# A change to a kernel

A Trainium2 kernel in raw Bass. Each change is traced through the code before it is run; then its result is given, and at the end why.

## The inputs

From the reference program:

~~~python
D_MODEL = 1024
BATCH = 1
SEQ = 512
DEPTH = 2
MLA_HEADS = 8
MLA_Q_LORA = 256
MLA_KV_LORA = 128
MLA_NOPE = 64
MLA_ROPE = 32
MLA_V = 64
MLA_WIDTH = MLA_HEADS * MLA_V
DIFF_HEADS = 4
DIFF_HEAD_DIM = 64
DIFF_WIDTH = DIFF_HEADS * 2 * DIFF_HEAD_DIM
DIFF_ROT = DIFF_HEAD_DIM // 4
ROPE_THETA = 500000.0
Q_BLOCK = 128
DEEPNORM_ALPHA = (2 * DEPTH) ** 0.25
DEEPNORM_BETA = (8 * DEPTH) ** -0.25
LN_EPS = 1e-5
RMS_EPS = 1e-6
IN_SPLITS = (MLA_Q_LORA, MLA_KV_LORA, MLA_ROPE, MLA_WIDTH,
             DIFF_WIDTH, DIFF_WIDTH, DIFF_WIDTH, DIFF_WIDTH, 2 * D_MODEL)
IN_COLS = sum(IN_SPLITS)
SSM_WIDTH = 512
SSM_GROUP = 16
SSM_GROUPS = SSM_WIDTH // SSM_GROUP
SSM_STATE = 64
LOG_DT_MIN = math.log(1e-3)
LOG_DT_MAX = math.log(1e-1)
ATTN_HEADS = 8
HEAD_DIM = 64
ATTN_WIDTH = ATTN_HEADS * HEAD_DIM
D_FF = 2816
FFN_RES = 0.5
N_SUB = 3
IN_WIDTH = SSM_WIDTH + 3 * ATTN_WIDTH + ATTN_HEADS + 2 * D_MODEL
_drawn_inputs = setup_inputs
def setup_inputs(seed=0):
    out = dict(first_inputs(seed))
    for name, value in second_inputs(seed + 1).items():
        if name != "x":
            out[name + "_2"] = value
    return out
def setup_inputs(seed=0):
    import zlib
    import numpy as np
    out = dict(_drawn_inputs(seed))
    spreads = {}
    factors = {'g_q': 8.0,
     'w_q_up': 3.417,
     'g_kv': 8.0,
     'w_kv_up': 3.075,
     'diff_lambda': 2.829,
     'g_diff': 8.0,
     'w_branch_a': 3.06,
     'b_merge': 8.0,
     'mod_b_2': 2.9,
     'norm_pre_2': 4.306,
     'norm_post_2': 5.621,
     'ssm_a_re_2': 200.0,
     'ssm_a_im_2': 65.64,
     'ssm_log_dt_2': 80.832,
     'ssm_b_re_2': 118.52,
     'ssm_b_im_2': 114.736,
     'ssm_c_re_2': 126.632,
     'ssm_c_im_2': 125.856}
    for name, (base, spread) in spreads.items():
        noise = np.random.default_rng([zlib.crc32(name.encode()), seed]).standard_normal(out[name].shape)
        drawn = base * np.exp(spread * noise) if base else spread * noise
        out[name] = __import__('jax').numpy.asarray(drawn.astype(out[name].dtype))
    for name, factor in factors.items():
        out[name] = (out[name] * factor).astype(out[name].dtype)
    return out
~~~

## The kernel

This version passes the check below. Parts that the changes do not touch are left out, as marked.

~~~python
import math
import numpy as np
import concourse.bass as bass
from concourse import mybir
from contextlib import ExitStack
F32 = mybir.dt.float32
F32R = mybir.dt.float32r
ALU = mybir.AluOpType
ACT = mybir.ActivationFunctionType
AX = mybir.AxisListType
P = 128
D = 1024
# ... lines 13 to 120 left out
def values(nc, pe, ring, b0, xh, xl, out, after=None):
    banks = [out(t) for t in range(TT)]
    for b in range(4):
# ... lines 124 to 132 left out
        if after is not None:
# ... lines 134 to 153 left out
def first_block(nc, block, mem, consts, own, prev, after, bank, xT, xh, xl, l, w_in, g_q, w_q_up, g_kv, w_kv_up,
# ... lines 155 to 180 left out
    PX = [mem(f"PX{i}", [P, T], F32) for i in range(4)]
# ... lines 182 to 192 left out
    krT, tmp = PX[2], PX[3]
# ... lines 194 to 199 left out
    G1 = [mem(f"G1_{m}", [P, T], F32, over="KTr", skip=8 * T * m) for m in range(NG1)] + [PX[0], PX[2]] * 2
    G2 = [mem(f"G2_{m}", [P, T], F32, over="KTr", skip=8 * T * m + 4 * T) for m in range(NG1)] + [PX[1], PX[3]] * 2
# ... lines 202 to 262 left out
    NCH, NGR = MODC // P, MODC // 512
# ... lines 264 to 269 left out
    before = [max((d for d in range(i) if slot_of[d] is not None and slot_of[d] == slot_of[i]), default=-1) for i in range(NCH)]
    load_at, at = [], 0
    for i in range(NCH):
        if slot_of[i] is None:
# ... lines 274 to 276 left out
        at = max(at, first if before[i] < 0 else chunk_at[before[i]] + 9)
# ... lines 278 to 284 left out
    turned_after = [None if chunk_at[4 * g + 3] is None else chunk_at[4 * g + 3] + 1 for g in range(NGR)]
# ... lines 286 to 290 left out
    if prev is None:
# ... lines 292 to 365 left out
    def free(pe, label):
# ... lines 367 to 369 left out
        elif prev is not None:
# ... lines 371 to 388 left out
    def _(sp):
# ... lines 390 to 403 left out
        def modulation(i):
            slot, first = slot_of[i], i // 4 * 512
            if before[i] >= 0:
                sp.wait_ge(s_mused, chunks_used(before[i]))
# ... lines 408 to 428 left out
        if prev is None:
# ... lines 430 to 433 left out
        for n in range(B_END):
            if n < RING and prev is not None:
                sp.wait_ge(prev.ring.lo_done, prev.end + n - (RING - 1))
            if n == B_QD:
                if prev is not None:
                    sp.wait_ge(prev.s_spread, prev.spreads)
                for i, (ap, a) in enumerate(((g_q, V_GQ), (g_kv, V_GKV), (g_diff, V_GD), (b_merge, V_BM),
                                             (ln_gamma, V_LG), (ln_beta, V_LB), (c, V_C))):
                    k = ap.shape[1] // P
                    row = ap if ap is c else ap[bass.ds(l, 1)]
# ... lines 444 to 446 left out
            if n == 2 * RING:
                if prev is not None:
# ... lines 449 to 461 left out
    def _(pool):
        if prev is None:
# ... lines 464 to 467 left out
        for n in range(B_END):
            if n < RING and prev is not None:
# ... lines 470 to 472 left out
    def _(pe):
# ... lines 474 to 476 left out
        def product(out, n, s, kt, x, x_lo, wait=None, m=P):
            wh, wl = weights(n, s)
            for k in range(kt):
                if wait is not None:
# ... lines 481 to 484 left out
        if prev is None:
# ... lines 486 to 576 left out
        def fill(n):
            kind, m = filler(n)
            x, x_lo, kt = {"ba": (YAh, YAl, 4), "bb": (YBh, YBl, 4)}.get(kind, (xh, xl, KT))
# ... lines 580 to 592 left out
        def scores_a(j):
            p, q, side, h = place(j)
# ... lines 595 to 601 left out
        def attend_a(i, keys):
# ... lines 603 to 609 left out
            for k in keys:
                for side in range(2):
                    h, r = 2 * p + side, slice(side * VH, side * VH + VH)
                    ins = nc.tensor.matmul(out[r, c], VA[:, k, h * VH:(h + 1) * VH], PTr[side][:, k, c],
# ... lines 614 to 618 left out
        for j in range(NA):
# ... lines 620 to 624 left out
            turn_probs(("t", j), PX[j % 4])
# ... lines 626 to 655 left out
        for j in range(ND):
            pe.wait_ge(s_p, NA + j + 1)
            turn_probs(("td", j), PX[2 * (j % 2)])
# ... lines 659 to 728 left out
    def _(act):
# ... lines 730 to 734 left out
        if prev is None:
# ... lines 736 to 785 left out
        def exp_a(j):
# ... lines 787 to 789 left out
            read(nc.scalar.activation(PX[j % 4][:, :], held(("s", j))[:, :], ACT.Exp, bias=nmax[:, 0, j:j + 1],
# ... lines 791 to 798 left out
        for j in range(NA):
            if j + 2 < NA:
                exp_a(j + 2)
            p, q, side, h = place(j)
            keep_turned(("t", j), j, PTr[side][:, :, q * P:(q + 1) * P])
        def exp_d(j):
            for m in range(2):
                act.wait_ge(s_nm, NA + 2 * j + m + 1)
                act.wait_ge(s_tr, NA + max(j - 1, 0))
                read(nc.scalar.activation(PX[2 * (j % 2) + m][:, :], held(("sd", j, m))[:, :], ACT.Exp,
# ... lines 809 to 853 left out
        def hi_next(n):
            if after is not None:
# ... lines 856 to 868 left out
        for m in range(KT):
            act.wait_ge(s_norm, m + 1)
            nc.scalar.activation(xT[:, m, :], xT[:, m, :], ACT.Identity, bias=vcol[:, V_LB + m:V_LB + m + 1]).then_inc(s_final, 1)
            if after is not None:
# ... lines 873 to 877 left out
    def _(dve):
        step = Count(s_dve)
        V = nc.vector
        if prev is None:
# ... lines 882 to 889 left out
        step.done(dve, V.tensor_copy(PX[0][:, 0:4 * DH], held("lam")[:, 0:4 * DH]))
        pl = PX[0][:, 0:4 * DH].rearrange("p (a b d) -> p a b d", a=2, b=2)
# ... lines 892 to 961 left out
        def chunks(n):
            if n <= B_GA + 3 or B_T < n < B_OUT:
                for g in turns.get(n - 1, ()):
# ... lines 965 to 998 left out
        for j in range(NA):
# ... lines 1000 to 1003 left out
            V.tensor_scalar(PX[j % 4][:, :], PX[j % 4][:, :], rinv[:, 0, j:j + 1], None, ALU.mult).then_inc(s_p, 1)
# ... lines 1005 to 1016 left out
        def probs_d(j):
            wait_read(dve, ("sd", j, 1))
            wait_read(dve, ("sd", j, 0))
            a, b = PX[2 * (j % 2)], PX[2 * (j % 2) + 1]
# ... lines 1021 to 1155 left out
        def low_next(m):
            if after is not None:
# ... lines 1158 to 1176 left out
def second_block(nc, mem, consts, ring, bank, xT, xh, xl, l, mod_b, norm_pre,
                 norm_post, ffn_w_in, ffn_w_out, mix_w_in, forget_b, a_re, a_im, log_dt, b_re, b_im,
                 c_re, c_im, ssm_d, glu_w, attn_w_out, mix_w_out, mod_cols):
    ident, mask, ones, eps, u_dram, y_dram, g_dram = consts
# ... lines 1181 to 1206 left out
    PX = macc + sqt
# ... lines 1208 to 1218 left out
    mem.at = big
    QT = mem("QT2", [P, HF // 2, T], F32)
    KTr = mem("KT2", [P, HF // 2, T], F32)
    VT = mem("VT", [P, TT, SW], F32)
    Cr, Ci = mem("Cr", [P, GP, 9, SG], F32), mem("Ci", [P, GP, 9, SG], F32)
    Btr, Bti = mem("Btr", [P, GP, P], F32), mem("Bti", [P, GP, P], F32)
    Mt = mem("Mt", [P, NG, P], F32)
    us = mem("us", [P, 4, CH, NC], F32)
    Kn = mem("Kn", [P, CH, P], F32)
    PWr, PWi = mem("PWr", [P, CH, GP], F32), mem("PWi", [P, CH, GP], F32)
    places = dict(w1=0, w2=1, re=2, ex=3, co=4, s1=5, a=6, b=7, fr=8, fi=9, tx=10, dt=11, em1=11, kf=12, y=12, m2=12,
                  r=13, x=13, cm1=13, k=14, n=14, sh=14, ki=15, yr=15)
    def home(x):
        i = places[x]
        return dict(over="vcol2", skip=64 * i) if i < 8 else dict(over="ones", skip=64 * i)
    small = {x: mem(x, [P, GP], mybir.dt.int32 if x == "ki" else F32, **home(x)) for x in places}
    small.update((x, mem(x, [P, GP], F32)) for x in ("rho", "u_r", "u_i", "v_r", "v_i"))
    ki = small["ki"]
    PW0r, PW0i = (mem(x, [P, CH, GP], F32, over="rstd", skip=1024 + 512 * i) for i, x in enumerate(("PW0r", "PW0i")))
    b1, b2 = (mem(x, [P, GP, SG], F32, over="acc2", skip=1024 * i) for i, x in enumerate(("b1", "b2")))
    mem.at = big
    fwide = mem("fwide", [P, KT, P], F32, over="VT")
    fwh, fwl = mem("fwh", [P, KT, P], F32R, over="Kn"), mem("fwl", [P, KT, P], F32R, over="VT", skip=4 * KT * P)
    half = 4 * GP * NC
    T1r, T1i = mem("T1r", [P, GP, P], F32, over="Mt"), mem("T1i", [P, GP, P], F32, over="Mt", skip=4 * GP * P)
    ct = [mem(f"ct{i}", [P, GP, CH, SG], F32, over=x) for i, x in enumerate(("Btr", "Bti"))]
    ccol = mem("ccol", [P, 2, GP, SG], F32, over="Mt")
    crow = mem("crow", [P, 2, 4, 2, SP_], F32, over="Mt", skip=4096)
    z1, z2 = (mem(x, [P, GP, NC // 2], F32, over="Mt", skip=8192 + i * half // 2) for i, x in enumerate(("z1", "z2")))
    tt_ = [mem(f"tt{i}", [P, GP, P], F32, over="Btr", skip=i * 4 * GP * P) for i in range(2)]
    U = mem("U", [P, NG, NC], F32, over="us")
    Er, Ei = (mem(x, [P, GP, NC], F32, over="th0", skip=i * half) for i, x in enumerate(("Er", "Ei")))
    sa, sb = (mem(x, [P, GP // 2, NC], F32, over="Btr", skip=i * half // 2) for i, x in enumerate(("sa", "sb")))
    Zr, Zi, Xr = (mem(x, [P, GP, NC], F32, over="Btr", skip=(1 + i) * half) for i, x in enumerate(("Zr", "Zi", "Xr")))
    Yc = mem("Yc", [P, NG, NC], F32, over="Btr")
    gt = mem("gt", [P, 4, T], F32, over="Btr")
    ych = mem("ych", [P, 4, CH, NC], F32, over="Bti")
    zh, zl = mem("zh", [P, 4, T], F32R, over="Bti"), mem("zl", [P, 4, T], F32R, over="Btr")
    gtv = gt[:, :, :].rearrange("p t (c s) -> p t s c", s=CH)
    stg = [mem(f"stg{i}", [P, T], F32, over=x) for i, x in enumerate(("Br", "rstd"))]
    gr = [mem(f"gr{i}", [P, T], F32, over="us", skip=4 * T * i) for i in range(4)]
    PTr = [mem(f"PT2{i}", [P, TT, P], F32, over="Kn", skip=i * 16 * P) for i in range(2)]
    oh, ol = mem("oh", [P, 4, T], F32R, over="Cr"), mem("ol", [P, 4, T], F32R, over="Ci")
    MH, ML = mem("MH2", [P, KT, T], F32R, over="QT2"), mem("ML2", [P, KT, T], F32R, over="Mt")
    fl = [mem(f"fl{i}", [P, T], F32, over="acc2", skip=i * 4 * T) for i in range(2)]
    cum = fl[1]
    cum_hl = mem("cum_hl", [P, T], F32R, over="fl0")
    nmax, rsum, rinv = (mem(x, [P, 32], F32, over="PWr", skip=128 * i) for i, x in enumerate(("nm2", "rs2", "ri2")))
    ring = ring.signals(sem)
    evac = [sem(f"evacuated{b}") for b in range(8)]
    names = ("vectors_in", "vectors_turned", "vectors_ready", "c_ready", "modulation", "h_split",
             "square", "square_taken", "y_scaled", "y_square", "y_cross", "sums_taken", "mean_ready", "root_ready", "root_spread",
# ... lines 1271 to 1277 stand in the diff
    s = {x: sem(x) for x in names}
    used, turn = [0] * 8, {}
    def hold(label, b):
        turn[label] = (b, used[b])
        used[b] += 1
    def hold_loop(label, banks, times):
        turn[label] = {b: used[b] for b in banks}
        for b in banks:
            used[b] += times
    hold("vec", 5)
    hold("norm0", 7)
    hold("pre0", 4)
    hold_loop("in0", range(4), FT // 2)
    hold_loop("out0", range(2), KT // 2)
    hold("prow", 5)
    for label, b in (("sq0", 7), ("ysq0", 6), ("ycr0", 5), ("post0", 4), ("pre1", 7)):
        hold(label, b)
    hold("crow_r", 5)
    hold("crow_i", 6)
    for q in ("u", "k", "q"):
        for t in range(4):
            hold((q, t), t)
    hold("f", 4)
    for t in range(4):
        hold(("v", t), t)
    NF = 2 * KT
    NFA = 10
    parts = [(f, range(a, b)) for i in range(0, NF - NFA, 3) for f, cuts in
             zip(range(NFA + i, NFA + i + 3), ((0, 3, 6, 8), (0, 3, 6, 8), (0, 4, 8))) for a, b in zip(cuts, cuts[1:])]
    hold(("g", 0), 0)
    hold(("g", 1), 1)
    for i in range(2):
        hold(("kt", i), 2 + i)
    for i in range(8):
        hold(("bt", i), 4 + i % 4)
    for i in range(2):
        hold(("xr", i), 4 + i)
        hold(("xi", i), 6 + i)
    for f in range(2, NFA):
        hold(("g", f), f % 4)
    NI = HF * TT
    NS = NI // 2
    for f in range(NFA, NF):
        hold(("g", f), 7)
    for j in range(8):
        hold(("t", j), 4)
    for i in range(4):
        hold(("y", i), 5)
    for j in range(NI):
        hold(("s", j), j % 4)
        if j >= 8:
            hold(("t", j), 4 + j % 2)
    for p in range(HF // 2):
        hold(("o", p), 6)
    for m in range(KT):
        for i, x in enumerate(("zv", "zg", "ab")):
            hold((x, m), 3 * (m % 2) + i)
    for m in range(KT):
        hold(("mo", m), m % 4)
    for label, b in (("sq1", 7), ("ysq1", 6), ("ycr1", 5), ("post1", 4), ("pre2", 7)):
        hold(label, b)
    hold_loop("in1", range(4), FT // 2)
# ... lines 1340 to 1347 stand in the diff
    def free(pe, label):
        b, k = turn[label]
        if k:
            pe.wait_ge(evac[b], k)
        return bank[b]
    def held(label):
        return bank[turn[label][0]]
    def read(ins, label):
        return ins.then_inc(evac[turn[label][0]], 1)
    def wait_read(eng, label):
        b, k = turn[label]
        eng.wait_ge(evac[b], k + 1)
    def taken(i, m):
        if i == 1:
            b, k = turn[("mo", m)]
            return evac[b], k + 1
        return evac[m % 2], turn[f"out{i // 2}"][m % 2] + m // 2 + 1
    B_IN = (0, 44 + 32 + 16 + 32 + 8)
    B_OF = (B_IN[0] + 44, B_IN[1] + 44)
    B_U = B_OF[0] + 32
    B_K, B_Q, B_V, B_G = B_U + 4, B_U + 8, B_U + 12, B_U + 16
    B_MG = B_G + NF
    B_MO = B_MG + 2 * KT
    B_END = B_OF[1] + 32
    assert B_MO + 8 == B_IN[1]
    CUT = [0, 6, 12, 17, 22]
    def lay(ap):
        return ap[bass.ds(l, 1)].rearrange("a (k p) c -> p (a k) c", p=P)
    mix, glu, awo, mwo = lay(mix_w_in), lay(glu_w), lay(attn_w_out), lay(mix_w_out)
    fin = [ffn_w_in[bass.ds(l, 1), i].rearrange("a (k p) c -> p (a k) c", p=P) for i in range(2)]
    fout = [ffn_w_out[bass.ds(l, 1), i].rearrange("a (k p) c -> p (a k) c", p=P) for i in range(2)]
    def rows(ap):
        if len(ap.shape) == 3:
            return ap[bass.ds(l, 1)].rearrange("a i (k c) -> (a i k) c", c=P)
        return ap[bass.ds(l, 1)].rearrange("a (k c) -> (a k) c", c=P)
    work = ExitStack()
    block = work.enter_context(nc.Block())
    @block.sync
    def _(sp):
        def parameters():
            sp.dma_start(prow[0:GP, :], a_re[bass.ds(l, 1)].rearrange("a (g h) p -> (a g) (h p)", h=2)).then_inc(s["params_in"], 16)
            sp.dma_start(prow[GP:2 * GP, :], a_im[bass.ds(l, 1)].rearrange("a (g h) p -> (a g) (h p)", h=2)).then_inc(s["params_in"], 16)
            sp.dma_start(ldt[2 * GP:3 * GP, :], log_dt[bass.ds(l, 1)].rearrange("a (g h) -> (a g) h", h=2)).then_inc(s["params_in"], 16)
            for dst, ap in ((Br, b_re), (Bi, b_im)):
                sp.dma_start(dst[:, :, :], ap[bass.ds(l, 1)].rearrange("a (g h) p n -> (h p) (a g) n", h=2)).then_inc(s["params_in"], 16)
            with nc.allow_non_contiguous_dma(reason="eight columns and eight numbers"):
                sp.dma_start(fw[:, :, :], mix[:, :, M_F:M_F + HF]).then_inc(s["params_in"], 16)
            for a in range(4):
                own = ssm_d[bass.ds(l, 1)].rearrange("a (q j h m) -> a q j h m", q=2, j=CH, h=2)[:, a % 2, :, a // 2, :]
                sp.dma_start(dmat[32 * a:32 * a + SG, :, :], own.broadcast_to([SG, CH, SG])).then_inc(s["params_in"], 16)
        def ffn(sub):
            def hidden(i):
                for b in range(4):
                    col = i * (2 * P) + (b // 2 * P + b % 2 * FF)
                    cols = bass.ds(col, P) if not isinstance(i, int) else slice(col, col + P)
                    fetch(sp, ring, i * 4 + (B_IN[sub] + b), b, fin[sub][:, :, cols])
            hidden(0)
            if sub == 0:
                parameters()
            with nc.sync.Fori(1, FT // 2) as i:
                hidden(i)
            with nc.sync.Fori(0, KT) as i:
                for b in range(4):
                    fetch(sp, ring, i * 4 + (B_OF[sub] + b), b, fout[sub][:, CUT[b]:CUT[b + 1], bass.ds(i * P, P)])
        ffn(0)
        def column(n, first, m):
            fetch(sp, ring, n, n % 4, mix[:, :, first + m * P:first + (m + 1) * P])
        def gate(f):
# ... lines 1416 to 1422 stand in the diff
            for v in range(2):
                sp.dma_start(ring.raw[n % 4][:, v * 512:(v + 1) * 512].rearrange("p (k c) -> p k c", k=4),
                             glu[:, :, v * D + m * P:v * D + (m + 1) * P]).then_inc(ring.load[n % 4], 16)
        def column_out(m):
            fetch(sp, ring, B_MO + m, m % 4, mwo[:, :, m * P:(m + 1) * P])
        def merge_block(i):
            if i % 2 == 0:
                glu_block(i // 2)
            else:
                fetch(sp, ring, B_MG + i, (B_MG + i) % 4, awo[:, :, i // 2 * P:(i // 2 + 1) * P])
        for m in range(4):
            column(B_U + m, M_U, m)
        for m in range(4):
            column(B_K + m, M_K, m)
        sp.wait_ge(ring.used, B_U)
        for i, ap in enumerate((c_re, c_im)):
            for d in range(2):
                sp.dma_start(crow[:, i, :, d, :], ap[bass.ds(l, 1)].rearrange("a (t g) m p -> (g m) (a t) p", t=4)).then_inc(s["c_rows"], 16)
        for m in range(4):
            column(B_Q + m, M_Q, m)
        for t in range(4):
            wait_read(sp, ("u", t))
        sp.dma_start(u_dram.rearrange("(t p) c -> p t c", p=P), us[:, :, :, :].rearrange("p t s c -> p t (s c)")).then_inc(s["u_out"], 16)
        for b in range(4):
            fetch(sp, ring, B_V + b, b, mix[:, 2 * b:2 * b + 2, M_V:M_V + SW])
        sp.wait_ge(s["u_out"], 16)
        uv = u_dram.rearrange("(g n) (s c) -> n s g c", n=SG, s=CH)
        for t in range(CH):
            sp.dma_start(U[t * SG:(t + 1) * SG, :, :], uv[:, t, :, :]).then_inc(s["u_in"], 16)
        def taps(*steps):
            for t in steps:
                for a in range(4):
                    to = Mt[t * SG:(t + 1) * SG, :, 0:(CH - t) * SG].rearrange("p (q j h) c -> p q j h c", q=2, h=2)[:, a % 2, :, a // 2, :]
                    sp.dma_start(to, Kn[32 * a:32 * a + SG, :, t * SG:P]).then_inc(s["m_in"], 16)
        for f in range(8):
            gate(f)
        for f in range(2):
            gate_out(f)
            gate(8 + f)
        sp.wait_ge(s["m_cleared"], 1)
        sp.wait_ge(s["skip_added"], 4)
        for i in range(4):
            taps(2 * i, 2 * i + 1)
            gate_out(2 + i)
            gate(10 + i)
        for f in (6, 7):
            gate_out(f)
            gate(8 + f)
        for f in (8, 9):
            gate_out(f)
            merge_block(f - 8)
        gate_out(10)
        merge_block(2)
        wait_read(sp, ("y", 3))
        yv = y_dram.rearrange("(g m) (t c) -> m t g c", m=SG, t=CH)
        for t in range(CH):
            sp.dma_start(yv[:, CH - 1 - t, :, :], Yc[t * SG:(t + 1) * SG, :, :]).then_inc(s["y_out"], 16)
        sp.wait_ge(s["y_out"], 16 * 8)
        sp.dma_start(ych[:, :, :, :].rearrange("p t s c -> p t (s c)"), y_dram.rearrange("(t p) c -> p t c", p=P)).then_inc(s["y_in"], 16)
        gate_out(11)
# ... lines 1483 to 1490 stand in the diff
                    if i < 2 * KT:
                        merge_block(i)
                    else:
                        column_out(i - 2 * KT)
            sp.wait_ge(s["merged"], m - 1)
            for v in range(2):
                sp.dma_start(gr[m % 2 * 2 + v][:, :], g_dram[2 * (KT - 1 - m) + v]).then_inc(s[f"gate_in{m % 2}"], 16)
        for m in range(4, KT):
            column_out(m)
        ffn(1)
    def loads(n, b):
        return n // 4 + (min(max((n - B_MG) // 4 + 1, 0), KT // 2) if b % 2 == 0 else 0)
    @block.gpsimd
    def _(pool):
        for b in range(4):
            split_lo(nc, pool, ring, b, b, BLK)
        def quads(first, end):
            with nc.gpsimd.Fori(0, (end - first) // 4) as i:
                for b in range(4):
                    split_lo(nc, pool, ring, i * 4 + (first + b), b, BLK)
        quads(4, B_G + 4)
        for b in range(2):
            split_lo(nc, pool, ring, B_G + 4 + b, b, BLK)
        pool.wait_ge(s["b_turned"], 8)
        nc.gpsimd.memset(Mt[:, :, :].rearrange("p g c -> p (g c)"), 0.0).then_inc(s["m_cleared"], 1)
        for b in range(2, 4):
            split_lo(nc, pool, ring, B_G + 4 + b, b, BLK)
        quads(B_G + 8, B_END)
    @block.tensor
    def _(pe):
        def weights(n, b):
            pe.wait_ge(ring.lo_done, n + 1)
            return ring.hi[b], ring.lo[b]
        def product(out, n, b, kt, x, x_lo, wait=None, off=0, k0=0, total=None, at=0):
            wh, wl = weights(n, b)
            total = total or kt
            for k in range(kt):
                if wait is not None:
                    pe.wait_ge(wait, at + k0 + k + 1)
                cc = slice(off + k * P, off + k * P + P)
                last = mm3(nc, out, wh[:, cc], wl[:, cc], x[:, k0 + k, :], x_lo[:, k0 + k, :],
                           k0 + k == 0, k0 + k == total - 1)
            return last
        def products(labels, n0, x, x_lo, at, banks=None):
            banks = banks or [free(pe, label) for label in labels]
            order = [(k, b) for k in range(KT - 2) for b in range(4)] + [(k, b) for b in range(4) for k in (KT - 2, KT - 1)]
            for k, b in order:
                if b == 0:
                    pe.wait_ge(s["h_split"], at + k + 1)
                wh, wl = weights(n0 + b, b) if k == 0 else (ring.hi[b], ring.lo[b])
                cc = slice(k * P, k * P + P)
                last = mm3(nc, banks[b], wh[:, cc], wl[:, cc], x[:, k, :], x_lo[:, k, :], k == 0, k == KT - 1)
# ... lines 1543 to 1689 left out
        def scores(g):
            p, q = divmod(g, TT)
            n = (q + 1) * P
            out = [free(pe, ("s", 2 * g + side))[:, 0:n] for side in range(2)]
            for side in range(2):
                r = slice(side * 64, side * 64 + 64)
                nc.tensor.matmul(out[side], QT[r, p, q * P:n], KTr[r, p, 0:n], start=True, stop=False)
            for side in range(2):
                h, r = 2 * p + side, slice(side * 64, side * 64 + H2)
                nc.tensor.matmul(out[side], pick[r, h:h + 1].broadcast_to([H2, P]), cum_hl[r, 0:n], start=False, stop=False)
            for side in range(2):
                nc.tensor.matmul(out[side][:, q * P:n], ident_r[:, :], mask_r[:, :], start=False, stop=True).then_inc(s["scores"], 1)
        def y_product(i):
            if i == 0:
                pe.wait_ge(s["m_in"], 16 * 32)
                pe.wait_ge(s["states"], 4)
# ... lines 1706 to 1713 left out
            last.then_inc(s["chunk_out"], 1)
        def turn_probs(j):
# ... lines 1716 to 1718 left out
            for k in range(q + 1):
                last = nc.tensor.transpose(out[:, k * P:(k + 1) * P], PX[j % 4][:, k * P:(k + 1) * P], ident[:, :])
            last.then_inc(s["turned"], 1)
        def attend(g):
# ... lines 1723 to 1725 left out
            for side in range(2):
                wait_read(pe, ("t", 2 * g + side))
            for k in range(q + 1):
                for side in range(2):
                    h, r = 2 * p + side, slice(side * 64, side * 64 + 64)
                    ins = nc.tensor.matmul(out[r, c], VT[:, k, h * 64:(h + 1) * 64], PTr[side][:, k, :],
# ... lines 1732 to 1763 left out
    def _(act):
        def hi(n, i=None, step=0):
# ... lines 1766 to 1768 left out
            if i is None:
# ... lines 1770 to 1829 left out
                    hi(n + 4 + b)
                act.wait_ge(ring.used, n + 4)
                take_y(2 * sub, m, bank[m % 2]).then_inc(evac[m % 2], 1)
                if sub == 0 and m == 0:
                    act.wait_ge(s["r_ready"], 1)
                    nc.scalar.activation(small["tx"][:, :], small["r"][:, :], ACT.Tanh, scale=0.5).then_inc(s["tanh_r"], 1)
                if sub == 0 and m == 2:
                    act.wait_ge(s["x_ready"], 1)
                    nc.scalar.activation(small["tx"][:, :], small["x"][:, :], ACT.Tanh, scale=0.5).then_inc(s["tanh_x"], 1)
                    act.wait_ge(s["angle_ready"], 1)
                    nc.scalar.activation(small["s1"][:, :], small["yr"][:, :], ACT.Sin).then_inc(s["sines"], 1)
                    nc.scalar.activation(small["sh"][:, :], small["yr"][:, :], ACT.Sin, scale=0.5).then_inc(s["sines"], 1)
                if m == KT - 2:
                    sqrt_table()
            exit_norm(2 * sub)
            hi(b_of + 4 * KT + 3)
        for k in range(KT):
            if k >= 2:
                act.wait_ge(s["square_taken"], k - 1)
            nc.scalar.activation(sqt[k % 2][:, :], xT[:, k, :], ACT.Square).then_inc(s["square"], 1)
        act.wait_ge(s["mean_ready"], 1)
        root(pre_r, "norm0")
        for n in range(4):
            hi(B_IN[0] + n)
        shifts(0)
        ffn(0)
        shifts(1)
        for t in range(4):
            act.wait_ge(ring.used, B_U + t + 1)
            read(nc.scalar.activation(us[:, t, :, :], held(("u", t)).rearrange("p (c s) -> p s c", s=CH), ACT.Copy), ("u", t))
            hi(B_U + 4 + t)
        for q, dst, b0, scale in (("k", KTr, B_K, 1.0), ("q", QT, B_Q, 64 ** -0.5)):
            for t in range(4):
                act.wait_ge(ring.used, b0 + t + 1)
                read(nc.scalar.activation(dst[:, t, :], held((q, t)), ACT.Copy, scale=scale), (q, t))
                hi(b0 + 4 + t)
        act.wait_ge(s["f_logits"], 1)
        act.wait_ge(s["params_in"], 16 * 10)
        nc.scalar.activation(fl[1][:, :], held("f")[:, :], ACT.Identity, bias=fb[:, :]).then_inc(s["f_biased"], 1)
        read(nc.scalar.activation(fl[0][:, :], held("f")[:, :], ACT.Abs, bias=fb[:, :]), "f")
        wait_read(act, "f")
        nc.scalar.activation(fl[0][:, :], fl[0][:, :], ACT.Exp, scale=-1.0).then_inc(s["f_exp"], 1)
        act.wait_ge(s["f_exp"], 1)
        nc.scalar.activation(fl[0][:, :], fl[0][:, :], ACT.Ln, bias=ones[:, 3, 0:1]).then_inc(s["f_log"], 1)
        for t in range(3):
            hi(B_G + t)
        for t in range(4):
            act.wait_ge(ring.used, B_V + 4)
            read(nc.scalar.activation(VT[:, t, :], held(("v", t)), ACT.Copy), ("v", t))
            if t == 0:
                hi(B_G + 3)
        def gate(f):
# ... lines 1882 to 1891 stand in the diff
        gate(0)
        gate(1)
        for i in range(2):
            act.wait_ge(s["k_taps"], i + 1)
            read(nc.scalar.activation(Kn[:, 4 * i:4 * i + 4, :].rearrange("p j c -> p (j c)"), held(("kt", i)), ACT.Copy), ("kt", i))
        act.wait_ge(s["b_powers"], 2)
        for i in range(8):
            act.wait_ge(s["b_turned"], i + 1)
            dst = (Btr, Bti)[i // 4]
            read(nc.scalar.activation(dst[:, i % 4 * 4:i % 4 * 4 + 4, :].rearrange("p g c -> p (g c)"), held(("bt", i)), ACT.Copy), ("bt", i))
        for f in range(2, NFA):
            gate(f)
        def take_chunk(i):
            act.wait_ge(s["chunk_out"], i + 1)
            read(nc.scalar.activation(Yc[:, 16 * (i // 2):16 * (i // 2) + 16, :].rearrange("p (g h) c -> p h g c", h=2)[:, i % 2], held(("y", i)).rearrange("p (g c) -> p g c", g=8), ACT.Copy), ("y", i))
        def gelu(j):
            t, what = divmod(j - 18, 2)
            if what == 0 and 0 <= t < 4:
                act.wait_ge(s["y_in"], 16)
                nc.scalar.activation(gtv[:, t, :, :], ych[:, t, :, :], ACT.Square).then_inc(s["gelu_square"], 1)
            if what == 0 and 0 <= t - 1 < 4:
                act.wait_ge(s["gelu_arg"], t)
                nc.scalar.activation(gt[:, t - 1, :], gt[:, t - 1, :], ACT.Tanh, scale=math.sqrt(2 / math.pi)).then_inc(s["gelu_tanh"], 1)
        def exps(j):
# ... lines 1916 to 1921 stand in the diff
        def keep_pair(p):
            act.wait_ge(s["attended"], 2 * p + 2)
            nc.scalar.activation(oh[:, p, :], held(("o", p)), ACT.Copy).then_inc(s["o_high"], 1)
        for j in range(4):
            exps(j)
# ... lines 1927 to 1932 stand in the diff
            if side:
                g = j // 2
# ... lines 1935 to 1942 stand in the diff
                if KT - 1 in ks:
                    gate(f)
            gelu(j)
        keep_pair(HF // 2 - 1)
        for m in range(KT):
            n = B_MG + 2 * m
            act.wait_ge(ring.used, n + 1)
            if m >= 2:
                act.wait_ge(s["merged"], m - 1)
            read(nc.scalar.activation(PX[m % 2][:, :], held(("zg", m)), ACT.Tanh, scale=0.5), ("zg", m))
            hi(n + 4)
            hi(n + 5)
        for m in range(KT):
            act.wait_ge(ring.used, B_MO + m + 1)
            read(take_y(1, m, held(("mo", m))), ("mo", m))
            if m < KT - 1:
                hi(B_MO + 4 + m)
            if m == 0:
                sqrt_table()
        exit_norm(1)
        hi(B_MO + 4 + KT - 1)
        shifts(2)
        ffn(1)
    @block.vector
    def _(dve):
        step = Count(s["dve_step"])
        V, S = nc.vector, small
        def tt(out, a, b, op):
            step.done(dve, V.tensor_tensor(out, a, b, op))
        def ts(out, a, x, op0, y=None, op1=None):
            ins = V.tensor_scalar(out, a, x, None, op0) if op1 is None else V.tensor_scalar(out, a, x, y, op0, op1)
            step.done(dve, ins)
        def stt(out, a, x, b, op0, op1):
            step.done(dve, V.scalar_tensor_tensor(out, a, x, b, op0, op1))
        MUL, ADD, SUB = ALU.mult, ALU.add, ALU.subtract
        def cmul(outr, outi, ar, ai, br, bi, t1, t2):
            tt(t1, ar, br, MUL)
            tt(t2, ai, bi, MUL)
            tt(outr, t1, t2, SUB)
            tt(t1, ar, bi, MUL)
            tt(t2, ai, br, MUL)
            tt(outi, t1, t2, ADD)
        dve.wait_ge(s["vectors_turned"], 1)
        step.done(dve, V.tensor_copy(fb[:, :], held("vec")[:, V_FB:NV]))
        read(V.tensor_copy(vcol[:, 0:V_FB], held("vec")[:, 0:V_FB]), "vec")
        wait_read(dve, "vec")
        flat = modc[:, :, :, :].rearrange("p i j k -> p (i j k)")
        V.tensor_tensor(flat[:, None, :], mod_cols[:, bass.ds(l, 1), :], vcol[:, None, 0:MODC // P], ADD).then_inc(s["modulation"], 1)
        dve.wait_ge(s["modulation"], 1)
        stt(pre_s[:, :, :], modc[:, :, 1, :], 1.0, vcol[:, V_NP:V_NP + 24].rearrange("p (i k) -> p i k", i=NSUB), ADD, MUL)
        tt(post_s[:, :, :], modc[:, :, 2, :], vcol[:, V_NQ:V_NQ + 24].rearrange("p (i k) -> p i k", i=NSUB), MUL)
        ts(post_s[:, 0, :], post_s[:, 0, :], 0.5, MUL)
# ... lines 1995 to 2031 left out
        def exit_norm(i):
# ... lines 2033 to 2056 left out
            def added(k):
# ... lines 2058 to 2061 left out
                V.tensor_tensor(xT[:, k, :], xT[:, k, :], y[:, k, :], ADD).then_inc(s["y_sum"], 1)
            def scaled(k):
                dve.wait_ge(s["y_sum"], 8 * i + k + 1)
# ... lines 2065 to 2069 left out
            if i == 2:
# ... lines 2071 to 2074 left out
                dve.wait_ge(s["y_sum"], 8 * i + KT)
# ... lines 2076 to 2284 left out
            a, b = sa[:, :, 1:NC], sb[:, :, 1:NC]
            tt(a, xr, er, MUL)
            tt(b, xi, ei, MUL)
            tt(Zr[:, g, 1:NC], a, b, ADD)
            read(V.tensor_tensor(a, xi, er, MUL), ("xi", i))
            read(V.tensor_tensor(b, xr, ei, MUL), ("xr", i))
            wait_read(dve, ("xi", i))
            wait_read(dve, ("xr", i))
            tt(Zi[:, g, 1:NC], a, b, SUB)
        rows_ = [x[:, :, :].rearrange("p g c -> p (g c)") for x in (Xr, Zr, Zi)]
        step.done(dve, V.tensor_tensor_scan(rows_[1], rows_[0], rows_[1], 0.0, MUL, ADD))
        step.done(dve, V.tensor_tensor_scan(rows_[2], rows_[0], rows_[2], 0.0, MUL, ADD))
        for i in range(2):
            g = slice(8 * i, 8 * i + 8)
            er, ei, zr, zi = (x[:, g, :] for x in (Er, Ei, Zr, Zi))
            t1, t2 = sa[:, :, :], sb[:, :, :]
            tt(t1, zr, er, MUL)
            tt(t2, zi, ei, MUL)
            V.tensor_tensor(Xr[:, g, :], t1, t2, SUB).then_inc(s["states"], 1)
            dve.wait_ge(s["states"], 2 * i + 1)
            tt(t1, zr, ei, MUL)
            tt(t2, zi, er, MUL)
            V.tensor_tensor(zi, t1, t2, ADD).then_inc(s["states"], 1)
            dve.wait_ge(s["states"], 2 * i + 2)
        def gelu(j):
            t, what = divmod(j - 19, 2)
            if what == 0 and 0 <= t < 4:
                dve.wait_ge(s["gelu_square"], t + 1)
                ts(gt[:, t, :], gt[:, t, :], 0.044715, MUL, 1.0, ADD)
                V.tensor_tensor(gtv[:, t, :, :], gtv[:, t, :, :], ych[:, t, :, :], MUL).then_inc(s["gelu_arg"], 1)
            t -= 1
            if what == 0 and 0 <= t < 4:
                dve.wait_ge(s["gelu_tanh"], t + 1)
                stt(gtv[:, t, :, :], gtv[:, t, :, :], 1.0, ych[:, t, :, :], ADD, MUL)
                ts(zh[:, t, :], gt[:, t, :], 0.5, MUL)
                V.scalar_tensor_tensor(zl[:, t, :], gt[:, t, :], 0.5, zh[:, t, :].bitcast(F32), MUL, SUB).then_inc(s["z_split"], 1)
        def maximum(j):
            dve.wait_ge(s["scores"], j + 1)
            V.tensor_reduce(nmax[:, j:j + 1], held(("s", j))[:, 0:(place(j)[1] + 1) * P], AX.X, ALU.max, negate=True).then_inc(s["maxima"], 1)
        def low_pair(p):
            dve.wait_ge(s["o_high"], p + 1)
            read(V.tensor_tensor(ol[:, p, :], held(("o", p)), oh[:, p, :].bitcast(F32), SUB), ("o", p))
        def scaled_probs(j):
            n = (place(j)[1] + 1) * P
            wait_read(dve, ("s", j))
            step.done(dve, V.reciprocal(rinv[:, j:j + 1], rsum[:, j:j + 1]))
            V.tensor_scalar(PX[j % 4][:, 0:n], PX[j % 4][:, 0:n], rinv[:, j:j + 1], None, MUL).then_inc(s["probs"], 1)
        for j in range(4):
            maximum(j)
        scaled_probs(0)
        scaled_probs(1)
        for g in range(NS):
            p, q = divmod(g, TT)
# ... lines 2338 to 2348 stand in the diff
        for m in range(KT):
            ta, tb = (gr[m % 2 * 2 + v][:, :] for v in range(2))
            if m < 2:
                wait_read(dve, ("g", 15 - 2 * m))
            else:
                dve.wait_ge(s[f"gate_in{m % 2}"], 32 * (m // 2))
            wait_read(dve, ("zg", m))
            read(V.scalar_tensor_tensor(PX[2][:, :], PX[m % 2][:, :], 1.0, held(("zv", m)), ADD, MUL), ("zv", m))
            wait_read(dve, ("zv", m))
            stt(PX[2][:, :], ta, 1.0, PX[2][:, :], ADD, MUL)
            dve.wait_ge(ring.used, B_MG + 2 * m + 2)
            read(V.scalar_tensor_tensor(PX[3][:, :], tb, 1.0, held(("ab", m)), ADD, MUL), ("ab", m))
            wait_read(dve, ("ab", m))
            stt(PX[3][:, :], PX[2][:, :], 0.5, PX[3][:, :], MUL, ADD)
            ts(MH[:, m, :], PX[3][:, :], 0.5, MUL)
            V.scalar_tensor_tensor(ML[:, m, :], PX[3][:, :], 0.5, MH[:, m, :].bitcast(F32), MUL, SUB).then_inc(s["merged"], 1)
            dve.wait_ge(s["merged"], m + 1)
        for m in range(KT):
            cross(1, m)
        exit_norm(1)
        ffn(1)
    work.close()
    first, last = min(x.num for x in sems), max(x.num for x in sems)
    assert last - first + 1 == len(sems)
    nc.sync.sem_clear(range(first, last + 1))
    nc.all_engine_barrier()
    ctx.close()
class Memory:
    def __init__(self, nc, base, end):
        self.nc, self.at, self.end, self.place, self.tag = nc, base, end, {}, ""
    def __call__(self, name, shape, dtype, over=None, skip=0):
        size = 4
        for x in shape[1:]:
            size *= x
        size = (size + 31) // 32 * 32
        if over is None:
            at = self.at
            self.at += size
            assert self.at <= self.end, (name, self.at - self.end)
        else:
            at = self.place[over] + skip
        self.place[name] = at
        return self.nc.alloc_sbuf_tensor_at(name + self.tag, shape, dtype, offset=at)
def program(nc, out, arg):
    big_np, rope_np, lam_np = constants()
    rope_dram = nc.inline_tensor(rope_np, name="rotary")
    big = nc.inline_tensor(big_np, name="tables")
    lam_dram = nc.inline_tensor(lam_np, name="lambda_init")
    ctx = ExitStack()
    with ctx:
        base = (nc.sbuf_base + 31) // 32 * 32
        size = (nc.sbuf_usable_end - base) // 32 * 32 - 64
        ctx.enter_context(nc.sbuf_tensor("arena", [P, size // 4], F32))
# ... lines 2402 to 2413 left out
        u_dram, y_dram = (nc.dram_tensor(x, (SW, T), F32, kind="Internal").ap() for x in ("u_scratch", "y_scratch"))
        g_dram = nc.dram_tensor("g_scratch", (12, P, T), F32, kind="Internal").ap()
# ... lines 2416 to 2456 left out
        if SECOND:
            with nc.Fori(0, DEPTH) as l:
                second_block(nc, mem, (ident, mask, ones, eps, u_dram, y_dram, g_dram), ring, bank, xT, xh, xl, l,
# ... lines 2460 to 2482 left out
~~~

## The check

Each version is built for the chip and then run in the instruction-level simulator with its race detector on. The run must end, and the outputs must be finite and agree with the reference within bounds. A version can fail by a data race, a semaphore race, a deadlock, NaN or inf, wrong values, a read of memory that it has not written, or a refusal by the build. The simulator fills memory that was never written with NaN and refuses most reads of bytes that still belong to an earlier tile. The race detector takes semaphore waits and drains, with what follows from them, as order. Queue order serves between TensorE's matmuls and transposes, except in the row-tile case below; on another engine it does not order a compute instruction's write after an earlier compute instruction's read, whatever the distance. It also counts as data races, when nothing orders them, two engines on one PSUM bank and 32-partition quadrant, reads included; two matmuls from different row tiles of one tiling mode into one bank and quadrant; and two Pool instructions in which different Q7 cores both read or both write the same 16 partitions, the cores being counted from each operand's start partition. A wait on an engine's compute instruction covers its earlier compute instructions. Most reads of SBUF or PSUM bytes last written under another tensor's name are refused, padding included.

## Change 1, to the kernel above

~~~diff
--- before.py
+++ after.py
@@ -1271,7 +1271,7 @@
              "tanh", "hidden", "params_in", "dt_spread",
              "tanh_r", "tanh_x", "sines", "r_ready", "x_ready", "angle_ready", "c_rows", "c_turned", "c_cols",
              "b_powers", "b_turned", "c_powers", "k_taps", "m_cleared", "m_in", "u_out", "u_in", "injected",
-             "states", "chunk_out", "gate_out0", "gate_out1", "gate_in0", "gate_in1", "y_out", "y_in", "y_sum", "gelu_square", "gelu_arg", "gelu_tanh",
+             "states", "chunk_out", "gate_out0", "gate_out1", "gate_out2", "gate_out3", "gate_in0", "gate_in1", "y_out", "y_in", "y_sum", "gelu_square", "gelu_arg", "gelu_tanh",
              "skip_added", "z_split", "f_split", "f_logits", "f_biased", "f_exp", "f_log", "cum_ready", "scores", "maxima",
              "probs", "turned", "attended", "o_high", "merged", "dve_step", "tables", "pre_std", "post_ready",
              "scaled", "new_mean", "h_high", "y_added")
@@ -1340,8 +1340,11 @@
     hold_loop("out1", range(2), KT // 2)
     hold("sq2", 7)
     hold("post2", 4)
+    staged = [0, 0, 0, 0, 0, 1, 0, 2, 3, 1, 0, 1]
     def buffer(f):
-        return stg[f % 2] if f >= 4 else stg[0]
+        return (stg[0], stg[1], PX[3], PX[2])[staged[f]]
+    def kept(f):
+        return s[f"gate_out{staged[f]}"], 16 * (staged[0:f + 1].count(staged[f]))
     def place(j):
         p, q = divmod(j // 2, TT)
         return p, q, j % 2, 2 * p + j % 2
@@ -1416,7 +1419,7 @@
             column(B_G + f, (M_GA, M_GB)[f % 2], KT - 1 - f // 2)
         def gate_out(f):
             wait_read(sp, ("g", f))
-            sp.dma_start(g_dram[f], buffer(f)[:, :]).then_inc(s[f"gate_out{f % 2}"], 16)
+            sp.dma_start(g_dram[f], buffer(f)[:, :]).then_inc(kept(f)[0], 16)
         def glu_block(m):
             n = B_MG + 2 * m
             sp.wait_ge(ring.lo_done, n - RING + 1)
@@ -1483,8 +1486,8 @@
         merge_block(3)
         for i in range(4, 10):
             merge_block(i)
-        for i in range(2):
-            sp.wait_ge(s[f"gate_out{i}"], 16 * 6)
+        for f in (7, 8, 10, 11):
+            sp.wait_ge(*kept(f))
         for m in range(2, KT):
             if m > 2:
                 for i in range(2 * m + 4, 2 * m + 6):
@@ -1882,10 +1885,11 @@
             act.wait_ge(ring.used, B_G + f + 1)
             if f == 5:
                 act.wait_ge(s["cum_ready"], 1)
-            for i in range(2):
-                before = [d for d in range(min(f, 12)) if buffer(d) is stg[i]]
-                if f < 12 and buffer(f) is stg[i] and before:
-                    act.wait_ge(s[f"gate_out{before[-1] % 2}"], 16 * (before[-1] // 2 + 1))
+            if f == 7:
+                act.wait_ge(s["states"], 4)
+            sooner = [d for d in range(f) if f < 12 and staged[d] == staged[f]]
+            if sooner:
+                act.wait_ge(*kept(sooner[-1]))
             dst = buffer(f) if f < 12 else gr[(f // 2 + 1) % 2 * 2 + f % 2]
             read(nc.scalar.activation(dst[:, :], held(("g", f)), ACT.Tanh, scale=0.5), ("g", f))
             hi(B_G + 4 + f)
@@ -1916,6 +1920,8 @@
             n = (place(j)[1] + 1) * P
             if j >= 4:
                 act.wait_ge(s["turned"], j - 3)
+            if j in (2, 3):
+                act.wait_ge(*kept(10 - j))
             act.wait_ge(s["maxima"], j + 1)
             read(nc.scalar.activation(PX[j % 4][:, 0:n], held(("s", j))[:, 0:n], ACT.Exp, bias=nmax[:, j:j + 1],
                                       accum_out=rsum[:, j:j + 1]), ("s", j))
@@ -1927,6 +1933,8 @@
         act.wait_ge(s["m_in"], 16 * 32)
         for j in range(NI):
             p, q, side, h = place(j)
+            if side == q == 0 and p:
+                keep_pair(p - 1)
             act.wait_ge(s["turned"], j + 1)
             read(nc.scalar.activation(PTr[side][:, 0:q + 1, :],
                                       held(("t", j))[:, 0:(q + 1) * P].rearrange("p (k t) -> p k t", t=P), ACT.Copy), ("t", j))
@@ -1935,8 +1943,6 @@
                 for i in (2 * g + 4, 2 * g + 5):
                     if i < NI:
                         exps(i)
-                if q == 0 and p:
-                    keep_pair(p - 1)
                 if g < 4:
                     take_chunk(g)
                 f, ks = parts[g]
@@ -2338,11 +2344,11 @@
             for j in (2 * g + 2, 2 * g + 3):
                 if j < NI:
                     scaled_probs(j)
+            if q == 0 and p:
+                low_pair(p - 1)
             for j in (2 * g + 4, 2 * g + 5):
                 if j < NI:
                     maximum(j)
-            if q == 0 and p:
-                low_pair(p - 1)
             gelu(2 * g)
             gelu(2 * g + 1)
         low_pair(HF // 2 - 1)
~~~

### Trace

1. Hunks in order.
- `names` gains `gate_out2` and `gate_out3`.
- `staged` maps f = 0..11 to stg[0], stg[1], PX[3] or PX[2]. `kept(f)` gives the semaphore and the count after gate f's store.
- `gate_out` increments `kept(f)[0]`.
- SP's final waits become kept(7), (8), (10), (11).
- ACT `gate` waits `states` >= 4 at f = 7 and the previous store of the same buffer otherwise.
- `exps(2)` and `exps(3)` wait kept(8) and kept(7).
- ACT's `keep_pair(p - 1)` moves ahead of the first evacuation of pair p.
- DVE's `low_pair(p - 1)` moves ahead of the maxima.

2. Counts from `staged = [0,0,0,0,0,1,0,2,3,1,0,1]`.
- Buffer 0 holds f = 0,1,2,3,4,6,10, with counts 16,32,48,64,80,96,112.
- Buffer 1 holds 5,9,11, with 16,32,48.
- Buffer 2 (PX[3]) holds 7 at 16, and buffer 3 (PX[2]) holds 8 at 16.

SP issues the stores in rising f: 0,1, then 2..5, 6,7, 8,9, 10, 11. The counts match issue order.

3. Can two stores share a semaphore while both are in flight? The Trainium skill's DMA page warns that a count can then be filled by the later DMA. `gate_out(f)` waits for gate f's evacuation. Gate f itself waits `kept(sooner[-1])`, the full count of the previous store on that semaphore. Example: gate 10 waits gate_out0 >= 96, and only then can store 10 be issued. Each semaphore has one store in flight, so this is sound.

4. End of the staging. Before loading from `g_dram`, SP waits 16, 16, 112 and 48. These are the final totals of all four semaphores (7+3+1+1 = 12 stores). The first loads read g_dram[10] and g_dram[11], both landed.

5. The new write to PX[3] at f = 7. Who used those bytes? `PX = macc + sqt`; the allocations of macc, sqt and th0 are left out. Er and Ei start at th0 and span 2 * 4*16*64 = 8192 bytes if GP is 16 and NC is 64, so they may reach PX. Their last printed reads are `tt(t1, zr, ei, MUL)` and `tt(t2, zi, er, MUL)` for i = 1. The addition after these raises `states` to 4. ACT's wait covers these and every earlier DVE instruction. Gate 8 writes PX[2] later on the same ACT queue, behind the same wait. Between `states` and `maximum(0)` DVE only defines functions. y_product follows states and works on data outside Er and Ei: Xr lies over Btr. The later tile name is the PX name itself, written in full before the DMA reads it.

6. Can waiting for `states` at gate 7 lock up? States need the xr/xi products in banks 4 to 7, whose earlier users are the bt turns. ACT evacuates all eight before gate(2). U needs `u_in`, which SP issues before any gate fetch. If PE issued g2..g9 ahead of the injection, g8 and g9 would take banks 0 and 1, freed by gates 4 and 5. Their high weights come from `hi(B_G + 4 + f)` in those same gates. No block up to 10 needs gate 7 for its high weights: block 10's hi is in gate 6. The full PE order is left out. No printed cycle exists.

7. Can exps(2) and exps(3) lock up on stores 8 and 7? SP reaches gate_out(7) after fetching gates 10..14.
- Fetch 14 reuses block 10's raw slot, if the fetch rule matches the printed `lo_done` form. Its hi is in gate 6, and its low part needs block 6 used.
- Fetch 15, before gate_out(8), reuses block 11's slot. That needs hi from gate 7 and PE's g7.
- The stores need the evacuations of gates 7 and 8.

All are ahead of `exps` in ACT order. The taps need `m_cleared` and `skip_added`; gate 3 already waits kept(2), behind those same SP waits. `merge_block(0)` comes after gate_out(8), so it is not needed. The waits can be met.

8. Is the pairing right? j = 2 writes PX[2], and kept(10-2) = kept(8) is gate_out3, the store from PX[2]. j = 3 gives kept(7), gate_out2, PX[3]. Each overwrite follows its DMA read. exps(6) and exps(7) come later still.

9. Lighter waits on stg. Gate 9 needs only store 5, since 7 left stg[1]; SP reaches store 5 before fetch 13, and fetch 12 needs hi of block 8 from gate 4. Gate 8 no longer waits for store 6, as it writes PX[2]. Gate 10 waits for store 6. Gate 11 waits for store 9, which sits behind merge_block(0) and hence hi of block 12 in gate 8. Gate 5 keeps `cum_ready`. These close.

10. ACT's moved `keep_pair`. First trip: p = 1, j = 8, waits `attended` >= 2. Could PE's attend(3) sit behind the evacuation of ("t", 8), which ACT now does later? ACT writes PTr[side] at j = 8 behind only `turned` >= 9, while attend(3) reads that PTr. For the starting version to be race-free, attend(3) must be issued before turn_probs(8), so the `turned` wait covers it. The new wait is therefore no stronger than the one that follows it. The same holds at j = 16 and 24. `keep_pair(3)` stays at the end.

11. `oh` lies over Cr and `ol` over Ci. Is PE done with those before the earlier write? ACT took chunk 3 at g = 3 after `chunk_out` >= 4, before j = 8. DVE waits `o_high`, which ACT raises after that. Both writes are ordered behind y_product's reads.

12. DVE's moved `low_pair(0)` at g = 4. Before it: scaled_probs(10) and (11), whose exps ACT issued at g = 3. It waits `o_high` >= 1, thus ACT through j = 7 and attended 2. ACT through j = 7 needs maxima up to 12, made by DVE at g = 3. It does not need maximum(12) or (13), the ones now behind low_pair. PE's scores(6) needs banks 0 and 1 freed by exps(8) and (9), issued at g = 2, so it does not wait on DVE's g = 4 either. No cycle appears. A middle trip, g = 8, gives the same distances.

13. Bank 6: ACT's copy precedes DVE's subtraction through `o_high`. PE's next pair waits DVE's evacuation through `free` on ("o", p). No two engines meet there.

14. Semaphores: two more than before. The contiguity assertion covers whatever `sem` allocates, and the total is left out, against the 256 on the core, of which some are reserved. No SBUF is added. ACT writing SBUF and DMA reading it are legal.

15. Weighing: no fault was found. The riskiest access is gate 7's early write to PX[3], closed by `act.wait_ge(s["states"], 4)` for the DVE readers and by `act.wait_ge(*kept(10 - j))` for the overwrite. Residual risk lies in the unseen aliases of PX and the unseen PE order around the injection. The forecast is a pass.

Verdict before the run: it passes the check (chance of passing: 85 in 100).

### Result

The version passed the check. It also gave the right result on a Trainium2 chip.

## Why change 1 passed

A near version failed with a semaphore race:

~~~text
SemaphoreRace: Activation (I-16118) waits for semaphore $200 gate_out1 >= 48, which can be met by SP (I-11258) (incremented it to 48) and also by SP (I-11274) (incremented it to 64): on hardware the wait may pass after either.
~~~

From that version to this one (the hunks that bear on the fault; 2 others are left out):

~~~diff
--- before.py
+++ after.py
@@ -1341,6 +1341,9 @@
     hold("sq2", 7)
     hold("post2", 4)
+    staged = [0, 0, 0, 0, 0, 1, 0, 2, 3, 1, 0, 1]
     def buffer(f):
-        return stg[0] if f < 4 else {7: PX[3], 8: PX[2], 9: stg[1]}.get(f, stg[f % 2])
+        return (stg[0], stg[1], PX[3], PX[2])[staged[f]]
+    def kept(f):
+        return s[f"gate_out{staged[f]}"], 16 * (staged[0:f + 1].count(staged[f]))
     def place(j):
         p, q = divmod(j // 2, TT)
@@ -1417,5 +1420,5 @@
         def gate_out(f):
             wait_read(sp, ("g", f))
-            sp.dma_start(g_dram[f], buffer(f)[:, :]).then_inc(s[f"gate_out{f % 2}"], 16)
+            sp.dma_start(g_dram[f], buffer(f)[:, :]).then_inc(kept(f)[0], 16)
         def glu_block(m):
             n = B_MG + 2 * m
@@ -1885,8 +1888,7 @@
             if f == 7:
                 act.wait_ge(s["states"], 4)
-            for i in range(2):
-                before = [d for d in range(min(f, 12)) if buffer(d) is stg[i]]
-                if f < 12 and buffer(f) is stg[i] and before:
-                    act.wait_ge(s[f"gate_out{before[-1] % 2}"], 16 * (before[-1] // 2 + 1))
+            sooner = [d for d in range(f) if f < 12 and staged[d] == staged[f]]
+            if sooner:
+                act.wait_ge(*kept(sooner[-1]))
             dst = buffer(f) if f < 12 else gr[(f // 2 + 1) % 2 * 2 + f % 2]
             read(nc.scalar.activation(dst[:, :], held(("g", f)), ACT.Tanh, scale=0.5), ("g", f))
@@ -1920,5 +1922,5 @@
                 act.wait_ge(s["turned"], j - 3)
             if j in (2, 3):
-                act.wait_ge(s[f"gate_out{j - 2}"], 16 * (5 - j // 3))
+                act.wait_ge(*kept(10 - j))
             act.wait_ge(s["maxima"], j + 1)
             read(nc.scalar.activation(PX[j % 4][:, 0:n], held(("s", j))[:, 0:n], ACT.Exp, bias=nmax[:, j:j + 1],
~~~

The weak place is ACT's wait for an earlier store before it refills a staging tile. In the near version the stores signalled `gate_out{f % 2}`, so stores 1, 3, 5, 7 and 9 raised `gate_out1` to 16, 32, 48, 64 and 80. Gate 7 had moved to `PX[3]`, so gate 9's previous user of `stg[1]` was 5, and its wait was `gate_out1` >= 48. Nothing made store 7 wait for that wait to pass or for store 5 to land, and its increment to 64 is the second one that the message names. The message prints ids, not labels; gates 9, 5 and 7 follow from the counts.

Here `kept` ties the semaphore to the tile through `staged`. Store 7 signals `gate_out2`, and gate 9 waits for `gate_out1` >= 16, raised by store 5. The next increment of `gate_out1` is store 9's, and `wait_read(sp, ("g", f))` holds that store until gate 9 is read, after ACT's wait. `exps(3)` is cured as well: it waited for `gate_out1` >= 64 although store 9, which waited neither for that wait nor for store 7 to land, could already add 16, and now waits on `gate_out2`, which only store 7 raises.

The deciding rule is the message's: one wait must not be met by an increment that it did not count, unless that increment is ordered after the wait or after the increments that it counted. The Trainium skill's DMA page gives the danger: two DMAs in flight on one semaphore can fill a count before the first has landed.

The trace in hindsight. Step 3 decided it: it asked whether two stores can share a semaphore in flight and closed that with the full-count wait before each refill. Step 2's counts recount correctly: seven, three, one and one stores, with finals 112, 48, 16 and 16. Steps 8 and 9 pair the waits rightly. Steps 5, 6 and 10 leaned on left-out lines: the aliases of `PX`, the PE order around the injection, and attend(3) issued before turn_probs(8). Step 14 rested on an unseen semaphore total. The pass settles these doubts for the simulator, and the build accepted the total; the chip run gave the right result but does not show that the aliases and orders are free of races.

To carry over. When a staging buffer rotation stops being by parity, check that each completion semaphore follows the buffer and not the index: between a wait's count and the next increment of that semaphore, some line must hold the later DMA until the wait has passed or until the increments that it counts have arrived.
